# A change to a kernel

A Trainium2 kernel in Tile. Each change is traced through the code before it is run; then its result is given, and at the end why.

## The inputs

From the reference program:

~~~python
D_MODEL = 1024
BATCH = 1
SEQ = 512
DEPTH = 2
A_HEAD_DIM = 64
A_Q_HEADS = 8
A_KV_HEADS = 2
WINDOW = 128
ROPE_THETA = 10000.0
B_HEADS = 4
B_HEAD_DIM = 128
B_CONV = 4
B_CHUNK = 64
LRU_WIDTH = D_MODEL
LRU_BLOCKS = 4
LRU_CONV = 4
LRU_C = 8.0
D_FF = 4 * D_MODEL
A_Q_W = A_Q_HEADS * A_HEAD_DIM
A_KV_W = A_KV_HEADS * A_HEAD_DIM
B_W = B_HEADS * B_HEAD_DIM
HYB_SPLITS = (A_Q_W, A_KV_W, A_KV_W, 3 * B_W, B_W, B_HEADS, B_HEADS)
HYB_PROJ = A_Q_W + 2 * A_KV_W + 4 * B_W + 2 * B_HEADS
MIX_W = A_Q_W + B_W
N_HYB = (DEPTH + 1) // 2
N_REC = DEPTH // 2
DN_ALPHA = (2 * DEPTH) ** 0.25
DN_BETA = (8 * DEPTH) ** -0.25
LN_EPS = 1e-5
NORM_EPS = 1e-6
HEAD_DIM = 64
A_GROUPS = ((128, 1), (512, 4), (2048, 16))
A_HEADS_PER_GROUP = 4
A_HEADS = A_HEADS_PER_GROUP * len(A_GROUPS)
A_WIDTH = A_HEADS * HEAD_DIM
B_HEADS_2 = D_MODEL // HEAD_DIM
B_WIDTH = B_HEADS_2 * HEAD_DIM
N_A = DEPTH // 2
N_B = DEPTH - N_A
D_FF_2 = 2816
CONV_W = 3
ROPE_DIM = HEAD_DIM // 4
BLK = 128
def setup_inputs(seed=0):
    out = dict(first_inputs(seed))
    for name, value in second_inputs(seed + 1).items():
        if name != "x":
            out[name + "_2"] = value
    return out
def setup_inputs(seed=0):
    import zlib
    import numpy as np
    out = dict(_drawn_inputs(seed))
    spreads = {}
    factors = {'hyb_sinks': 26.336,
     'hyb_a_log': 3.104,
     'hyb_norm_w': 23.337,
     'rec_b_a': 51.386,
     'rec_b_x': 8.0,
     'conv_b_2': 4.932}
    for name, (base, spread) in spreads.items():
        noise = np.random.default_rng([zlib.crc32(name.encode()), seed]).standard_normal(out[name].shape)
        drawn = base * np.exp(spread * noise) if base else spread * noise
        out[name] = __import__('jax').numpy.asarray(drawn.astype(out[name].dtype))
    for name, factor in factors.items():
        out[name] = (out[name] * factor).astype(out[name].dtype)
    return out
~~~

## The kernel

This version passes the check below. Parts that the changes do not touch are left out, as marked.

~~~python
import itertools
from contextlib import ExitStack
import numpy as np
import concourse.bass as bass
import concourse.tile as tile
from concourse import mybir
from concourse._compat import with_exitstack
F32 = mybir.dt.float32
F32R = mybir.dt.float32r
I32 = mybir.dt.int32
AF = mybir.ActivationFunctionType
ALU = mybir.AluOpType
AX = mybir.AxisListType
PSUM = bass.MemoryType.PSUM
P = 128
T = 512
D = 1024
NT = T // P
KT = D // P
ALPHA = 4 ** 0.25
NEG = -1e30
def _consts():
# ... lines 23 to 55 left out
    where, at, parts = {}, 0, []
# ... lines 57 to 64 left out
_CONST, _WHERE = _consts()
def bcast(ap, shape):
    return ap.to_broadcast(shape)
def drain(gen):
    for _ in gen:
        pass
def weave(*parts):
    live = [[g, n, 0] for g, n in parts]
    while live:
        p = min(live, key=lambda q: (q[2] + 1) / q[1])
        p[2] += 1
        if next(p[0], p) is p:
            live.remove(p)
def chain_of(*gens):
    for g in gens:
        yield from g
class Core:
    def __init__(self, ctx, tc, a, out):
        self.tc, self.nc, self.a, self.out = tc, tc.nc, a, out
        pool = lambda name, bufs=1, **k: ctx.enter_context(tc.tile_pool(name=name, bufs=bufs, **k))
# ... lines 85 to 90 left out
        self.cst = self.cp.tile([P, _CONST.shape[1]], F32, name="cst")
        nid = _WHERE["ident"][1]
        nc.sync.dma_start(self.cst[:, :nid], a["const"][:, :nid])
        self.ones = self.cp.tile([P, P], F32, name="ones")
        nc.vector.memset(self.ones, 1.0)
        self.identr = self.cp.tile([16, 16], F32R, name="identr")
        nc.scalar.activation(self.identr, self.cst[:16, :16], AF.Copy)
        self.sel2 = self.cp.tile([48, 16], F32R, name="sel2")
        nc.vector.memset(self.sel2.bitcast(F32), 0.0)
        for at in (0, 32):
            nc.scalar.activation(self.sel2[at:at + 16], self.cst[:16, :16], AF.Copy)
        self.mhalf = self.cp.tile([P, 4], F32, name="mhalf")
        nc.vector.memset(self.mhalf, -0.5)
        self.x = self.cp.tile([P, NT, D], F32, name="x")
        self.n = 0
        self.pend, self.mids, self.lst = [], [], {}
    def consts(self, part):
        at = _WHERE["ident"][1], sum(_WHERE["qs"]), _CONST.shape[1]
        sl = slice(at[part], at[part + 1])
        self.nc.sync.dma_start(self.cst[:, sl], self.a["const"][:, sl])
    def c(self, name):
        at, n = _WHERE[name]
        return self.cst[:, at:at + n]
    def big(self, dt=F32, name="b"):
        return self.bp.tile([P, 512], dt, tag="b", name=name, bufs=30)
    def tmp(self, name="r", dt=F32, tag="r"):
        bufs = {"r": 4, "pr": 5, "pT": 2}[tag]
        return self.bp.tile([P, 512], dt, tag=tag, name=name, bufs=bufs)
    def ps(self, tag="mm"):
        bufs = {"acc": 4, "mm": 2, "tp": 2}[tag]
        return self.pp.tile([P, 512], F32, tag=tag, name=tag, bufs=bufs)
    def small(self, n, name, bufs=2, p=P):
        return self.wk.tile([P, n], F32, tag=name, name=name, bufs=bufs)[:p]
    def later(self, fn, keep=2):
        self.pend.append(fn)
        while len(self.pend) > keep:
            self.pend.pop(0)()
    def flush(self):
        self.mid()
        while self.pend:
            self.pend.pop(0)()
    def split(self, src, hi, lo):
        nc = self.nc
        nc.scalar.activation(hi, src, AF.Copy)
        nc.vector.tensor_tensor(lo, src, hi.bitcast(F32), op=ALU.subtract)
    def wtiles(self, ap, gain=None, ahead=0):
        _, kn, n = ap.shape
        W = 1040
        step = W // n
        out = []
        for s in range(0, kn, step):
            k = min(step, kn - s)
            m = k * n
            raw = self.wp.tile([P, W], F32, tag="raw", name="raw", bufs=3)
            hi = self.wp.tile([P, W], F32R, tag="whi", name="whi", bufs=5)
            lo = self.wp.tile([P, W], F32R, tag="wlo", name="wlo", bufs=5)
# ... lines 147 to 158 left out
    def wview(self, w):
        return w.rearrange("(k p) n -> p k n", p=P)
    def gemm_a(self, *args, **kw):
        drain(self.gemm_a_it(*args, **kw))
    def gemm_b(self, *args, **kw):
        drain(self.gemm_b_it(*args, **kw))
# ... lines 165 to 173 left out
                o = self.ps("mm")[:m]
# ... lines 175 to 184 left out
            outs += [(i, self.ps("acc")[:min(P, n - i * P)], cb, ws) for i in range((n + P - 1) // P)]
# ... lines 186 to 194 left out
    def mm3t(self, o, w, x, start, stop):
        nc = self.nc
        nc.tensor.matmul(o, w[0], x[0], start=start, stop=False)
        nc.tensor.matmul(o, w[0], x[1], start=False, stop=False)
        nc.tensor.matmul(o, w[1], x[0], start=False, stop=stop)
    def mm3(self, o, x, w, start, stop):
        nc = self.nc
        nc.tensor.matmul(o, x[0], w[0], start=start, stop=False)
        nc.tensor.matmul(o, x[0], w[1], start=False, stop=False)
        nc.tensor.matmul(o, x[1], w[0], start=False, stop=stop)
    def gemm_b_it(self, w, k0, kn, c0, n, lhs, cb, tok_outer=False, gain=None, early=False):
        nc = self.nc
        wv = self.wview(w)
        kc = 1040 // n
        few = n <= 260
        pss = {}
        def mm(tt, k, h, l):
            if tt not in pss:
                pss[tt] = self.ps("mm" if few else "acc")
            xh, xl = lhs(k, tt)
            o = pss[tt][:, :n]
            nc.tensor.matmul(o, xh, h, start=k == 0, stop=False)
            nc.tensor.matmul(o, xh, l, start=False, stop=False)
            nc.tensor.matmul(o, xl, h, start=False, stop=k == kn - 1)
        nk = 0 if few else kn if not tok_outer else max(0, kn - 4 * kc)
# ... lines 220 to 229 left out
        for tt in range(NT):
# ... lines 231 to 235 left out
    def new_xt(self):
        self.xh = self.bp.tile([P, KT, T], F32R, tag="xh", name="xh", bufs=1)
        self.xl = self.bp.tile([P, KT, T], F32R, tag="xl", name="xl", bufs=1)
        return [(self.xh[:, k], self.xl[:, k]) for k in range(KT)]
    def to_xt(self, src, tt):
        nc = self.nc
        for g in range(2):
            pt = self.ps(("tp", "mm")[g])
            for k in range(4):
                nc.tensor.transpose(pt[:, k * P:(k + 1) * P], src[g][:, k * P:(k + 1) * P], self.c("ident"))
            pv = pt.rearrange("p (k t) -> p k t", k=4)
            sl = (slice(None), slice(4 * g, 4 * g + 4), slice(tt * P, (tt + 1) * P))
            self.split(pv, self.xh[sl], self.xl[sl])
    def to_ot(self, src):
        nc = self.nc
        pt = self.ps("tp")
        for k in range(4):
            nc.tensor.transpose(pt[:, k * P:(k + 1) * P], src[:, k * P:(k + 1) * P], self.c("ident"))
        hi, lo = self.big(F32R, "oth"), self.big(F32R, "otl")
        self.split(pt, hi, lo)
        v = lambda t: t.rearrange("p (k t) -> p k t", k=4)
        return v(hi), v(lo)
    def row_bcast(self, ap1, n, name, bufs=1):
        t = self.wk.tile([P, n], F32, tag=name, name=name, bufs=bufs)
        self.nc.sync.dma_start(t, bass.AP(tensor=ap1.tensor, offset=ap1.offset, ap=[[0, P], [1, n]]))
        return t
    def load_params(self):
# ... lines 263 to 269 left out
        self.pat, at = {}, 0
        for name, aps in names.items():
            self.pat[name] = at
            for ap in aps:
                v = ap.rearrange("(r p) -> r p", p=P) if len(ap.shape) == 1 else ap.rearrange("j (r p) -> (j r) p", p=P)
                s = 0
                while s < v.shape[0]:
                    m = min(v.shape[0] - s, P - at % P)
                    self.nc.sync.dma_start(self.prow[at % P:at % P + m, at // P], v[s:s + m])
                    at += m
                    s += m
        self.prows = at
    def turn_params(self):
        self.pcol = self.cp.tile([P, self.prows], F32, name="pcol")
        pt = self.ps("tp")
        for i in range(0, self.prows, P):
            n = min(P, self.prows - i)
            self.nc.tensor.transpose(pt[:, i:i + n], self.prow[:n, i // P], self.c("ident")[:n, :n])
        self.nc.scalar.activation(self.pcol, pt[:, :self.prows], AF.Copy)
    def row_gain(self, i):
        at = self.pat["gain"] + i * KT
        return self.pcol[:, at:at + KT]
    def params(self, name):
        return self.pcol[:, self.pat[name]:]
    def softplus(self, o, x, shape):
        nc = self.nc
        p, n = shape
        t = self.tmp("sp", tag="pr").rearrange("p (i n) -> p i n", i=4)
        ab, z, w, w2 = (t[:p, i, :n] for i in range(4))
        nc.scalar.activation(ab, x, AF.Abs)
        nc.scalar.activation(z, ab, AF.Exp, scale=-1.0)
        nc.vector.tensor_scalar(w, z, 2.0, None, op0=ALU.add)
        nc.vector.reciprocal(w, w)
        nc.vector.tensor_tensor(w, z, w, op=ALU.mult)
        nc.vector.tensor_tensor(w2, w, w, op=ALU.mult)
        terms = 9
        nc.vector.tensor_scalar(z, w2, 2.0 / (2 * terms - 1), 2.0 / (2 * terms - 3), op0=ALU.mult, op1=ALU.add)
        for t in range(terms - 3, -1, -1):
            nc.vector.tensor_tensor(z, z, w2, op=ALU.mult)
            nc.vector.tensor_scalar(z, z, 2.0 / (2 * t + 1), None, op0=ALU.add)
        nc.vector.tensor_tensor(z, z, w, op=ALU.mult)
        nc.vector.scalar_tensor_tensor(o, x, 0.0, z, op0=ALU.max, op1=ALU.add)
    def rstd(self, v, n, eps):
        self.nc.gpsimd.tensor_scalar(v, v, eps, None, op0=ALU.add)
        self.nc.gpsimd.tensor_tensor(v, v, self.mhalf[:, :n], op=ALU.pow)
    def layer_norm(self, tt, h, g, b):
        nc = self.nc
        hs = [slice(i * 512, i * 512 + 512) for i in range(2)]
        if h == 0:
            self.lst[tt] = self.small(12, "st", NT)
        st = self.lst[tt]
        nc.vector.bn_stats(st[:, 6 * h:6 * h + 6], self.x[:, tt, hs[h]])
        if h == 0:
            return
        mv = self.small(2, "mv")
        nc.vector.bn_aggr(mv, st)
        self.rstd(mv[:, 1:2], 1, 1e-5)
        self.mid()
        for i in hs:
            x = self.x[:, tt, i]
            nc.vector.scalar_tensor_tensor(x, x, mv[:, 0:1], g[:, i], op0=ALU.subtract, op1=ALU.mult)
            nc.vector.scalar_tensor_tensor(x, x, mv[:, 1:2], b[:, i], op0=ALU.mult, op1=ALU.add)
    def ln_next(self, g1, b1):
        g = self.row_bcast(g1, D, "bg")
        b = self.row_bcast(b1, D, "bb")
        xt = self.new_xt()
        def done(tt, h):
            self.layer_norm(tt, h, g, b)
            if h == 1:
                self.later(lambda: self.to_xt(self.halves(self.x[:, tt]), tt))
        return xt, done
    def load_x(self, tt):
        xv = self.a["x"].rearrange("b (t p) d -> p (b t) d", p=P)
        self.nc.sync.dma_start(self.x[:, tt], xv[:, tt])
    def add_residual(self, tt, n0, ps, alpha):
        x = self.x[:, tt, n0:n0 + ps.shape[1]]
        if alpha is None:
            self.nc.vector.tensor_tensor(x, ps, x, op=ALU.add)
        else:
            self.nc.vector.scalar_tensor_tensor(x, x, alpha, ps, op0=ALU.mult, op1=ALU.add)
    def mlp(self, l, xt, after):
# ... lines 351 to 353 left out
        G = 8
        for g in range(4):
            hs = []
            def relu2(i, ps):
                r = self.tmp("r")
                nc.scalar.activation(r, ps, AF.Relu)
                nc.vector.tensor_tensor(r, r, r, op=ALU.mult)
                hi, lo = self.big(F32R, "hh"), self.big(F32R, "hl")
                self.split(r, hi, lo)
                hs.append((hi, lo))
            n = 512 if g == 0 else 0
            if n:
                self.lead(xt, (w1, 0, 256, relu2), (w1, 256, 256, relu2))
            self.gemm_a(w1, g * G * P + n, G * P - n, xt, relu2)
            lhs = lambda k, tt: tuple(h[:, tt * P:(tt + 1) * P] for h in hs[k])
            last = g == 3
            if last:
                nxt, done = after()
            for nh in range(2):
                def cb(tt, ps):
                    self.add_residual(tt, nh * 512, ps, ALPHA if g == 0 else None)
                    if last:
                        done(tt, nh)
                self.gemm_b(w2, g * G, G, nh * 512, 512, lhs, cb, tok_outer=last and nh == 1)
        return nxt
    def out_proj(self, w, k0, kn, lhs, done, alpha=None):
        for nh in range(2):
            def cb(tt, ps):
                self.add_residual(tt, nh * 512, ps, alpha)
                done(tt, nh)
            self.gemm_b(w, k0, kn, nh * 512, 512, lhs, cb, tok_outer=nh == 1)
# ... lines 385 to 403 left out
        pt = self.ps("tp")
# ... lines 405 to 414 left out
    def hybrid(self, after):
# ... lines 416 to 421 left out
        kT = self.big(name="kT")
        va = self.big(name="va")
        vav = va.rearrange("p (t d) -> p t d", d=P)
        def kv_cb(tt, ps):
            nc.scalar.activation(vav[:, tt], ps[:, P:], AF.Copy)
            kr = self.tmp("kr")
            v = kr[:, :P].rearrange("p (h f d) -> p h f d", f=2, d=32)
            self.rope_full(ps[:, :P], 2, tt, lambda f: v[:, :, f])
            def turn():
                pt = self.ps("tp")
                nc.tensor.transpose(pt[:, :P], kr[:, :P], ident)
                nc.scalar.activation(kT[:, tt * P:(tt + 1) * P], pt[:, :P], AF.Copy)
            self.later(turn, 1)
# ... lines 435 to 437 left out
        for tt in range(1, NT):
# ... lines 439 to 444 left out
        self.load_params()
        for tt in range(NT):
            self.to_xt(self.halves(self.x[:, tt]), tt)
            next(kv)
        qTs = {}
        def q_cb(tt, ps):
            qr = self.tmp("qr")
# ... lines 452 to 454 left out
            sn = bcast(self.c("sina")[:, None, None, tt * 32:(tt + 1) * 32], [P, 2, 4, 32])
            for f, op in ((0, ALU.subtract), (1, ALU.add)):
                t = self.tmp("rt")
                tv = t.rearrange("p (f s j d) -> p f s j d", f=2, s=2, d=32)
                nc.vector.tensor_tensor(tv[:, 0], src[:, :, :, f], cs, op=ALU.mult)
                nc.vector.tensor_tensor(tv[:, 1], src[:, :, :, 1 - f], sn, op=ALU.mult)
                nc.gpsimd.tensor_tensor(v[:, :, :, f], tv[:, 0], tv[:, 1], op=op)
            def turn():
                pt = self.ps("tp")
                for j in range(4):
                    nc.tensor.transpose(pt[:, j * P:(j + 1) * P], qr[:, j * P:(j + 1) * P], ident)
                qT = self.big(name="qT")
                nc.scalar.activation(qT, pt, AF.Copy)
                qTs[tt] = qT.rearrange("p (j t) -> p j t", t=P)
            self.later(turn, 1)
        self.gemm_b(w_in, 0, KT, 0, 512, lhs, q_cb, tok_outer=True)
        self.flush()
        self.turn_params()
        cw = self.params("hyb")
        self.consts(1)
        oT = {}
        pr = {}
        stat = {}
        def scores(n):
            nk = 1 if n == 0 else 2
            mask = self.c("msw")[:, P:] if n == 0 else self.c("msw")
            mx, nm, es = self.small(8, "mx"), self.small(8, "nm"), self.small(8, "es")
            stat[n] = nm, es
            for j in range(4):
                ps = self.ps("acc")
                pv = ps.rearrange("p (s k) -> p s k", s=2)
                b = self.tmp("pr", tag="pr")
                pr[n, j] = b.rearrange("p (s k) -> p s k", s=2)
                for s in range(2):
                    h = slice(s * 64, s * 64 + 64)
                    nc.tensor.matmul(pv[:, s, :nk * P], qTs[n][h, j], kT[h, (n + 1 - nk) * P:(n + 1) * P],
                                     start=True, stop=True)
                    c = s * 4 + j
                    nc.vector.tensor_tensor_reduce(pr[n, j][:, s, :nk * P], pv[:, s, :nk * P], mask, 0.125, NEG,
                                                   op0=ALU.add, op1=ALU.max, accum_out=mx[:, c:c + 1])
                yield
            nc.vector.tensor_tensor(mx, mx, sinks, op=ALU.max)
            nc.vector.tensor_scalar(nm, mx, -1.0, None, op0=ALU.mult)
            nc.vector.tensor_tensor(es, sinks, nm, op=ALU.add)
            nc.scalar.activation(es, es, AF.Exp)
        def values(n):
            nk = 1 if n == 0 else 2
            nm, es = stat[n]
            rs = self.small(8, "rs")
            po = self.ps("acc")
            for j in range(4):
                p = pr[n, j]
                for s in range(2):
                    c = s * 4 + j
                    nc.scalar.activation(p[:, s, :nk * P], p[:, s, :nk * P], AF.Exp, bias=nm[:, c:c + 1],
                                         accum_out=rs[:, c:c + 1])
                pT = self.p_transposed([p[:, s, b * P:(b + 1) * P] for s in range(2) for b in range(nk)])
                for s in range(2):
                    c = s * 4 + j
                    for kb in range(nk):
                        nc.tensor.matmul(po[:, c * 64:(c + 1) * 64], pT[:, s * nk + kb],
                                         vav[:, n + 1 - nk + kb, s * 64:(s + 1) * 64], start=kb == 0, stop=kb == nk - 1)
                yield
            nc.vector.tensor_tensor(rs, rs, es, op=ALU.add)
            nc.vector.reciprocal(rs, rs)
            o = self.tmp("oa")
            nc.vector.tensor_tensor(o.rearrange("p (h d) -> p h d", d=64), po.rearrange("p (h d) -> p h d", d=64),
                                    bcast(rs[:, :, None], [P, 8, 64]), op=ALU.mult)
            oT[n, 0] = self.to_ot(o)
            yield
        def window():
            for n in range(NT + 1):
                if n < NT:
                    yield from scores(n)
                if n:
                    yield from values(n - 1)
        ys = {}
        pn = self.ps("acc")
        def conv_cb(base):
            def cb(i, ps):
# ... lines 535 to 553 left out
        nc.scalar.activation(r8, r8, AF.Exp, scale=-0.5)
# ... lines 555 to 586 left out
        zs = {}
        ba = self.wk.tile([P, NT, 8], F32, tag="ba", name="ba", bufs=1)
# ... lines 589 to 609 left out
        def attn_out():
            for n0 in range(0, D, 256):
                def cb(tt, ps):
                    self.add_residual(tt, n0, ps, ALPHA)
                yield from self.gemm_b_it(wo, 0, 4, n0, 256, lambda k, tt: tuple(t[:, k] for t in oT[tt, 0]), cb)
        h4 = lambda t: t.rearrange("p (h k) -> p h k", h=4)
        m4 = lambda name: bcast(self.c(name)[:, None, :], [P, 4, P])
        u, qk, kt, egl = {}, {}, {}, {}
        sa = self.bp.tile([P, KT, T], F32, tag="xh", name="seta", bufs=1)
        sb = self.bp.tile([P, KT, T], F32, tag="xl", name="setb", bufs=1)
# ... lines 620 to 622 left out
        def pair(tt):
# ... lines 624 to 643 left out
            pd = self.ps("acc")
# ... lines 645 to 647 left out
            pd = self.ps("acc")
# ... lines 649 to 651 left out
            pd = self.ps("acc")
# ... lines 653 to 655 left out
            pk = self.ps("acc")
# ... lines 657 to 659 left out
            pk = self.ps("acc")
# ... lines 661 to 666 left out
            e = self.wk.tile([P, 4, 2], F32, tag="egl", name="egl", bufs=NT)
# ... lines 668 to 672 left out
            for h in range(4):
                nc.tensor.transpose(pt[:, h * P:(h + 1) * P], h4(tm)[:, h], ident)
            nc.scalar.activation(um, pt, AF.Copy)
            for n in range(1, 6):
                b = 1 << n
                odd, even = (lambda t, o=o: t.rearrange("p (m q) -> p m q", q=2 * b)[:, :, o:o + b] for o in (b, 0))
                yield
                nc.gpsimd.tensor_tensor(h4(al), h4(dec), m4(f"lev{n}"), op=ALU.mult)
                py = self.ps("acc")
                for h in range(4):
                    nc.tensor.matmul(h4(py)[:, h], h4(al)[:, h], h4(um)[:, h], start=True, stop=True)
                nc.scalar.activation(odd(y), odd(py), AF.Copy)
                yield
                p1 = self.ps("acc")
                for h in range(4):
                    nc.tensor.matmul(h4(p1)[:, h], h4(tm)[:, h], h4(y)[:, h], start=True, stop=True)
                nc.vector.tensor_tensor(odd(um), odd(um), odd(p1), op=ALU.subtract)
                if n < 5:
                    pt = self.ps("tp")
                    for h in range(4):
                        nc.tensor.transpose(pt[:, h * P:(h + 1) * P], h4(um)[:, h], ident)
                    nc.scalar.activation(even(tm), even(pt), AF.Copy)
            yield
            pu = self.ps("acc")
            for h in range(4):
                nc.tensor.matmul(h4(pu)[:, h], h4(um)[:, h], h4(vb)[:, h], start=True, stop=True)
            nc.scalar.activation(vb, pu, AF.Copy)
            u[tt] = h4(vb)
            pu = self.ps("acc")
            for h in range(4):
                nc.tensor.matmul(h4(pu)[:, h], h4(kb)[:, h], h4(um)[:, h], start=True, stop=True)
            for h in range(4):
                cp[h % 2](ys[4 + h][:, cs], h4(pu)[:, h])
            yield
        S = None
        st = [h4(self.tmp("st", tag="pr")) for _ in range(4)]
        def chain(tt):
            nonlocal S
            po = self.ps("mm")
            for s in range(2):
                yield
                r = slice(s * 64, s * 64 + 64)
                rc = slice(tt * P + s * 64, tt * P + s * 64 + 64)
                last = tt == NT - 1 and s == 1
                if S is None:
                    vn = u[tt]
                else:
                    pw = self.ps("acc")
                    for h in range(4):
                        nc.tensor.matmul(h4(pw)[r, h], ys[4 + h][:, rc], S[:, h], start=True, stop=True)
                    vn = st[2 + s]
                    nc.vector.tensor_tensor(vn[r], u[tt][r], h4(pw)[r], op=ALU.subtract)
                if not last:
                    pS = self.ps("acc")
                    for h in range(4):
                        nc.tensor.matmul(h4(pS)[:, h], kt[tt][r, h], vn[r, h], start=True, stop=True)
                    s2 = st[s]
                    if S is None:
                        nc.vector.tensor_copy(s2, h4(pS))
                    else:
                        nc.vector.tensor_tensor(s2, S, bcast(egl[tt][:, :, s:s + 1], [P, 4, P]), op=ALU.mult)
                        nc.vector.tensor_tensor(s2, s2, h4(pS), op=ALU.add)
                if S is not None:
                    for h in range(4):
                        nc.tensor.matmul(h4(po)[r, h], ys[h][:, rc], S[:, h], start=h == 0, stop=False)
                for h in range(4):
                    nc.tensor.matmul(h4(po)[r, h], qk[tt][r, h, r], vn[r, h], start=S is None and h == 0, stop=h == 3)
                if not last:
                    S = s2
            o = self.tmp("ob")
            sq = self.tmp("sq")
            nc.scalar.activation(o, po, AF.Copy)
            nc.vector.tensor_tensor(sq, o, o, op=ALU.mult)
            ms = self.small(4, "ms")
            nc.vector.tensor_reduce(ms, h4(sq), axis=AX.X, op=ALU.add)
            nc.gpsimd.tensor_scalar(ms, ms, 1.0 / P, None, op0=ALU.mult)
            self.rstd(ms, 4, 1e-6)
            nc.vector.tensor_tensor(h4(o), h4(o), bcast(ms[:, :, None], [P, 4, P]), op=ALU.mult)
            nc.vector.tensor_tensor(o, o, zs[tt], op=ALU.mult)
            oT[tt, 1] = self.to_ot(o)
        def together(*gens):
            gens = list(gens)
            while gens:
                for g in list(gens):
                    if next(g, 0) == 0:
                        gens.remove(g)
                yield
        weave((together(pair(0), pair(1)), 14), (attn_out(), 16))
        weave((together(pair(2), pair(3)), 14), (chain_of(chain(0), chain(1)), 4))
        nxt, done = after()
        ws = [self.wtiles(self.wview(wo)[:, k:k + 2, n:n + 512]) for n in (0, 512) for k in (4, 6)]
        def delta_out():
            for tt in range(NT):
                for nh in range(2):
                    ps = self.ps("mm")
                    for k in range(4):
                        self.mm3(ps, tuple(t[:, k] for t in oT[tt, 1]), ws[2 * nh + k // 2][k % 2], k == 0, k == 3)
                    self.add_residual(tt, nh * 512, ps, None)
                    done(tt, nh)
                    if tt < 2:
                        yield
# ... lines 774 to 791 left out
        xs, xp, gates, hs, hh = {}, {}, {}, {}, {}
        def conv(f, ps):
            y = self.big(name="xr")
            w = lambda t: pc[:, t * 8 + f:t * 8 + f + 1]
            nc.scalar.activation(y, ps, AF.Identity, scale=w(3), bias=pc[:, 32 + f:33 + f])
            for s in range(1, 4):
                nc.vector.scalar_tensor_tensor(y[:, s:], ps[:, :T - s], w(3 - s), y[:, s:], op0=ALU.mult, op1=ALU.add)
            hi, lo = self.big(F32R, "xrh"), self.big(F32R, "xrl")
            self.split(y, hi, lo)
            xs[f], xp[f] = y, (hi, lo)
        def gate_map(b, g, v):
            def run(ws):
                for i in range(2):
                    f = 2 * b + i
                    ps = self.ps("acc")
                    for k in range(2):
                        self.mm3t(ps, [w[:, i * P:(i + 1) * P] for w in ws[k]], xp[2 * b + k], k == 0, k == 1)
                    t = self.big(name="gt")
                    nc.scalar.activation(t, ps, AF.Tanh, scale=0.5, bias=pc[:, 40 + 8 * g + f:41 + 8 * g + f])
                    gates[g, f] = t
            return v[:, 2 * b:2 * b + 2], run
# ... lines 813 to 829 left out
        def gate(f, ps):
            g = self.tmp("ge")
            nc.scalar.activation(g, ps, AF.Gelu_apprx_tanh)
            nc.vector.tensor_tensor(g, hh[f], g, op=ALU.mult)
            hi, lo = self.big(F32R, "rh"), self.big(F32R, "rl")
            self.split(g, hi, lo)
            hs[f] = (hi, lo)
        wv = self.wview(w_in)
        def product(c0, cb):
            def run(ws):
                for i in range(2):
                    o = self.ps("mm")
                    for k in range(KT):
                        self.mm3t(o, [w[:, i * P:(i + 1) * P] for w in ws[k]], xt[k], k == 0, k == KT - 1)
                    cb(c0 // P % KT + i, o)
            return wv[:, :, c0:c0 + 256], run
        def maps(b):
            return [gate_map(b, 0, wav), gate_map(b, 1, wxv)]
# ... lines 848 to 862 left out
    def rstd2(self, st):
        o = st[:, :1]
        self.nc.gpsimd.tensor_scalar(o, o, st[:, 1:2], 1e-6, op0=ALU.add, op1=ALU.add)
        self.nc.gpsimd.tensor_tensor(o, o, self.mhalf[:, :1], op=ALU.pow)
        return o
    def halves(self, t):
        return [t[:, :512], t[:, 512:]]
    def norm_to_xt(self, tt):
# ... lines 871 to 875 left out
        r = self.rstd2(st)
        def scale():
            y = [self.big(name="y") for _ in range(2)]
            for h, src in enumerate(halves):
                nc.scalar.activation(y[h], src, AF.Copy, scale=r)
            self.later(lambda: self.to_xt(y, tt), 1)
        self.mids.append(scale)
    def mid(self):
        while self.mids:
            self.mids.pop(0)()
    def mix_out(self, w, kn, lhs, g, done):
        nc = self.nc
        ts = {}
        sts = {}
        for nh in range(2):
            def cb(tt, ps):
                self.norm_half(tt, nh, ps, g, ts, sts)
                if nh == 1:
                    done(tt)
            self.gemm_b(w, 0, kn, nh * 512, 512, lhs, cb, tok_outer=nh == 1)
    def norm_half(self, tt, nh, src, g, ts, sts, into=None):
        nc = self.nc
        sl = slice(nh * 512, nh * 512 + 512)
# ... lines 899 to 911 left out
    def conv_ffn(self, l, xt, g, done):
        nc = self.nc
        a = self.a
        F = 2816
# ... lines 916 to 918 left out
        acc = {}
        ts, sts = {}, {}
        groups = [(0, 6), (6, 8), (14, 8)]
        def conv(f, ps):
            y = self.tmp("cy", tag="pr")
            w = lambda t: pc[:, t * 44 + f:t * 44 + f + 1]
            nc.scalar.activation(y, ps, AF.Identity, scale=w(2), bias=w(3))
            for s in range(1, 3):
                nc.vector.scalar_tensor_tensor(y[:, s:], ps[:, :T - s], w(2 - s), y[:, s:], op0=ALU.mult, op1=ALU.add)
            return y
# ... lines 929 to 932 left out
                def gate_cb(i, ps):
                    y = conv(g0 + c + i, ps)
                    nc.scalar.activation(y, y, AF.Gelu_apprx_tanh)
                    gate[i] = y
                def val_cb(i, ps):
                    y = conv(22 + g0 + c + i, ps)
                    nc.vector.tensor_tensor(y, y, gate[i], op=ALU.mult)
                    hi, lo = self.big(F32R, "hh"), self.big(F32R, "hl")
                    self.split(y, hi, lo)
                    hs[c + i] = (hi, lo)
# ... lines 943 to 951 left out
                def cb(tt, ps):
                    if g0 == 0:
                        acc[tt, nh] = self.big(name="fa")
                        nc.vector.tensor_copy(acc[tt, nh], ps)
                        return
                    f = acc[tt, nh]
                    nc.vector.tensor_tensor(f, ps, f, op=ALU.add)
                    if last:
                        self.norm_half(tt, nh, f, g, ts, sts, f)
                        if nh == 1:
                            done(tt)
                self.gemm_b(w2, g0, gn, nh * 512, 512, lhs, cb, tok_outer=last and nh == 1)
    def dilated(self, xt):
# ... lines 965 to 970 left out
        MX, LS, O, qkT, v, pr, turns = {}, {}, {}, {}, {}, {}, []
        for g in range(3):
            MX[g], LS[g] = self.small(16, f"dm{g}", 1), self.small(16, f"dl{g}", 1)
        def gemm(g, i, cb):
            lhs = lambda k, tt: tuple(perm[g](h)[:, tt] for h in xt[k])
            return self.gemm_b_it(w, 0, KT, i * 768 + g * 256, 256, lhs, cb, gain=self.row_gain(0))
        def qk(g):
            t = {}
            def q_cb(tt, ps):
                t[tt] = self.big(name="qk")
                nc.scalar.activation(t[tt][:, :256], ps, AF.Copy)
            def k_cb(tt, ps):
                nc.scalar.activation(t[tt][:, 256:], ps, AF.Copy)
                x = t[tt].rearrange("p (h d) -> p h d", d=64)[:, :, :16].rearrange("p h (f d) -> p h f d", f=2)
                at = (min(g, 1) * 4 + tt) * 8
                cs = bcast(self.c("cosd")[:, None, None, at:at + 8], [P, 8, 2, 8])
                sn = bcast(self.c("sind")[:, None, None, at:at + 8], [P, 8, 2, 8])
                u = self.small(256, "ru")
                uc, us = (u[:, i * P:(i + 1) * P].rearrange("p (h f d) -> p h f d", f=2, d=8) for i in range(2))
                nc.vector.tensor_tensor(uc, x, cs, op=ALU.mult)
                nc.gpsimd.tensor_tensor(us, x, sn, op=ALU.mult)
                nc.gpsimd.tensor_tensor(x[:, :, 0], uc[:, :, 0], us[:, :, 1], op=ALU.subtract)
                nc.gpsimd.tensor_tensor(x[:, :, 1], uc[:, :, 1], us[:, :, 0], op=ALU.add)
                def turn():
                    pt = self.ps("tp")
                    for i in range(4):
                        nc.tensor.transpose(pt[:, i * P:(i + 1) * P], t[tt][:, i * P:(i + 1) * P], ident)
                    o = self.big(name="qkT")
                    nc.scalar.activation(o, pt, AF.Copy)
                    qkT[g, tt] = o.rearrange("p (i t) -> p i t", i=4)
                turns.append(turn)
                if len(turns) > 2:
                    turns.pop(0)()
            q, k = gemm(g, 0, q_cb), gemm(g, 1, k_cb)
            if g == 0:
# ... lines 1006 to 1008 left out
            yield from k
        def values(g):
            v[g] = [self.big(name="v") for _ in range(2)]
            def v_cb(tt, ps):
                nc.scalar.activation(v[g][tt // 2][:, tt % 2 * 256:tt % 2 * 256 + 256], ps, AF.Copy)
            yield from gemm(g, 2, v_cb)
        def scores(g):
            for tt in range(NT):
                while (g, tt) not in qkT:
                    turns.pop(0)()
                nb = 2 if g == 0 and tt > 0 else 1
                nm = self.small(4, "dnm")
                for j in range(2):
                    if g == 0 or j == 0:
                        ps = self.ps("acc")
                        pt = self.big(name="pr")
                    for s in range(2):
                        h = 2 * j + s
                        r = slice(s * 64, s * 64 + 64)
                        at = (s if g == 0 else h) * P * (2 if g == 0 else 1)
                        for b in range(nb):
                            nc.tensor.matmul(ps[:, at + b * P:at + (b + 1) * P], qkT[g, tt][r, j],
                                             qkT[g, tt - nb + 1 + b][r, 2 + j], start=True, stop=True)
                        pr[g, tt, h] = pt[:, at:at + nb * P]
                        mask = self.c("mg2") if g == 2 else self.c("mdil")[:, (2 - nb) * P:]
                        c = tt * 4 + h
                        nc.vector.tensor_tensor_reduce(pr[g, tt, h], ps[:, at:at + nb * P], mask, 0.125, NEG,
                                                       op0=ALU.add, op1=ALU.max, accum_out=MX[g][:, c:c + 1])
                    yield
                nc.vector.tensor_scalar(nm, MX[g][:, tt * 4:tt * 4 + 4], -1.0, None, op0=ALU.mult)
                for h in range(4):
                    c = tt * 4 + h
                    nc.scalar.activation(pr[g, tt, h], pr[g, tt, h], AF.Exp, bias=nm[:, h:h + 1],
                                         accum_out=LS[g][:, c:c + 1])
        def pv(g):
            O[g] = [self.big(name="do") for _ in range(2)]
            for tt in range(NT):
                nb = 2 if g == 0 and tt > 0 else 1
                po = self.ps("acc")
                blocks = [(h, b) for h in range(4) for b in range(nb)]
                for q in range(0, len(blocks), 4):
                    pT = self.p_transposed([pr[g, tt, h][:, b * P:(b + 1) * P] for h, b in blocks[q:q + 4]])
                    for i, (h, b) in enumerate(blocks[q:q + 4]):
                        vt = tt - nb + 1 + b
                        nc.tensor.matmul(po[:, h * 64:(h + 1) * 64], pT[:, i],
                                         v[g][vt // 2][:, vt % 2 * 256 + h * 64:vt % 2 * 256 + h * 64 + 64],
                                         start=b == 0, stop=b == nb - 1)
                    yield
                nc.scalar.activation(O[g][tt // 2][:, tt % 2 * 256:tt % 2 * 256 + 256], po[:, :256], AF.Copy)
        drain(qk(0))
        weave((scores(0), 8), (qk(1), 8))
        weave((scores(1), 8), (qk(2), 8))
        weave((scores(2), 8), (chain_of(values(0), values(1)), 8))
        wt = [self.tmp("dw", tag="pr")[:4] for _ in range(3)]
        ls = [self.tmp("dl", tag=t)[:4] for t in ("pr", "pr", "r")]
        for src, dst in ((MX, wt), (LS, ls)):
            for g in range(3):
                pt = self.ps("tp")
                for tt in range(NT):
                    nc.tensor.transpose(pt[:4, tt * P:(tt + 1) * P], src[g][:, tt * 4:tt * 4 + 4], ident)
                nc.scalar.activation(perm[g](dst[g]), pt[:4].rearrange("p (t l) -> p t l", t=4), AF.Copy)
        m0 = self.tmp("m0")[:4]
        nc.vector.tensor_tensor(m0, wt[0], wt[1], op=ALU.max)
        nc.vector.tensor_tensor(m0, m0, wt[2], op=ALU.max)
        for g in range(3):
            nc.vector.tensor_tensor(wt[g], wt[g], m0, op=ALU.subtract)
            nc.scalar.activation(wt[g], wt[g], AF.Exp)
            nc.vector.tensor_tensor(ls[g], ls[g], wt[g], op=ALU.mult)
# ... lines 1077 to 1085 left out
            pt = self.ps("mm")
# ... lines 1087 to 1103 left out
    def gain(self, l, i, tag):
        return self.row_bcast(self.a["norm_gains_2"][l, i], D, tag)
# ... lines 1106 to 1135 left out
        def q_cb(p):
            def cb(i, ps):
                for s in range(2):
                    r, o = (slice(x * 64, x * 64 + 64) for x in (s, 1 - s))
                    Q[p, s] = self.big(F32R, "fq")
                    nc.scalar.activation(Q[p, s][r], ps[r], AF.Copy)
                    nc.vector.tensor_tensor(Q[p, s][o], ps[r], Q[p, s][r].bitcast(F32), op=ALU.subtract)
            return cb
        def k_cb(p):
            def cb(i, ps):
                KL[p] = self.big(F32R, "fkl")
                for s in range(2):
                    r, o = (slice(x * 64, x * 64 + 64) for x in (s, 1 - s))
                    K[p, s] = self.big(F32R, "fk")
                    nc.scalar.activation(K[p, s][r], ps[r], AF.Copy)
                    nc.scalar.activation(K[p, s][o], ps[r], AF.Copy)
                    nc.vector.tensor_tensor(KL[p][r], ps[r], K[p, s][r].bitcast(F32), op=ALU.subtract)
            return cb
        def qk(p):
            yield from self.gemm_a_it(wq, p * P, P, xt, q_cb(p), 128, gq, 4)
            yield from self.gemm_a_it(wk, p * P, P, xt, k_cb(p), 128, gkv, 4)
        def vals(c):
            v[c] = [self.big(name="v") for _ in range(2)]
            def v_cb(tt, ps):
                nc.scalar.activation(v[c][tt // 2][:, tt % 2 * 256:tt % 2 * 256 + 256], ps, AF.Copy)
            yield from self.gemm_b_it(wk, 0, KT, D + c * 256, 256, lhs, v_cb, gain=gkv)
        oT, pr, rss, pos = {}, {}, {}, {}
# ... lines 1163 to 1165 left out
            pb = self.ps("acc")
# ... lines 1167 to 1175 left out
                ps = self.ps("acc")
# ... lines 1177 to 1213 left out
        def heads():
            yield from scores(0)
            for h in range(16):
                if h < 15:
                    yield from scores(h + 1)
                yield from values(h)
# ... lines 1220 to 1236 left out
        def ln_rms():
            g = self.row_bcast(a["ln2_g"][1], D, "bg")
            b = self.row_bcast(a["ln2_b"][1], D, "bb")
            xt = self.new_xt()
            def done(tt, h):
                self.layer_norm(tt, h, g, b)
                if h == 1:
                    self.norm_to_xt(tt)
            return xt, done
# ... lines 1246 to 1255 left out
                def done(tt):
                    if not nxt:
                        nxt.append(self.new_xt())
                    self.norm_to_xt(tt)
# ... lines 1260 to 1263 left out
                def store(tt):
                    for h in range(2):
                        sl = slice(h * 512, h * 512 + 512)
                        nc.sync.dma_start(ov[:, tt, sl], self.x[:, tt, sl])
                self.conv_ffn(l, xt, g3, store)
@with_exitstack
def tile_blocks(ctx: ExitStack, tc: tile.TileContext, a: dict, out: bass.AP):
    Core(ctx, tc, a, out).run()
_INS = ['x', 'hyb_w_in', 'hyb_sinks', 'hyb_conv_w', 'hyb_a_log', 'hyb_dt_bias', 'hyb_norm_w', 'hyb_w_out',
# ... lines 1273 to 1276 left out
_OUT = (1, T, D)
def kernel(**inputs):
# ... lines 1279 to 1282 left out
    for name in _INS + ["const"]:
        v = _CONST if name == "const" else np.ascontiguousarray(inputs[name])
        arrays[f"in_{name}_dram"] = v
        args[name] = nc.dram_tensor(f"in_{name}_dram", v.shape, mybir.dt.from_np(v.dtype), kind="ExternalInput").ap()
    out = nc.dram_tensor("out_0_dram", _OUT, F32, kind="ExternalOutput").ap()
# ... lines 1288 to 1292 left out
~~~

## The check

Each version is built for the chip and then run in the instruction-level simulator with its race detector on. The run must end, and the outputs must be finite and agree with the reference within bounds. A version can fail by a data race, a semaphore race, a deadlock, NaN or inf, wrong values, a read of memory that it has not written, or a refusal by the build. The simulator fills memory that was never written with NaN and refuses most reads of bytes that still belong to an earlier tile. Tile gives a tile its slot at its first write; tiles of one tag take their slots in the order in which the code first writes them, while other ready work may be reordered; a deadlock over slots is found when the kernel is built.

## Change 1, to the kernel above

~~~diff
--- before.py
+++ after.py
@@ -312,7 +312,7 @@
     def rstd(self, v, n, eps):
         self.nc.gpsimd.tensor_scalar(v, v, eps, None, op0=ALU.add)
         self.nc.gpsimd.tensor_tensor(v, v, self.mhalf[:, :n], op=ALU.pow)
-    def layer_norm(self, tt, h, g, b):
+    def layer_norm(self, tt, h, g, b, share=False):
         nc = self.nc
         hs = [slice(i * 512, i * 512 + 512) for i in range(2)]
         if h == 0:
@@ -325,6 +325,14 @@
         nc.vector.bn_aggr(mv, st)
         self.rstd(mv[:, 1:2], 1, 1e-5)
         self.mid()
+        if share and tt < 3:
+            nc.vector.scalar_tensor_tensor(mv[:, 0:1], mv[:, 0:1], -1.0, mv[:, 1:2], op0=ALU.mult, op1=ALU.mult)
+            for i in hs:
+                x = self.x[:, tt, i]
+                nc.scalar.activation(x, x, AF.Identity, scale=mv[:, 1:2], bias=mv[:, 0:1])
+                nc.vector.tensor_tensor(x, x, g[:, i], op=ALU.mult)
+                nc.gpsimd.tensor_tensor(x, x, b[:, i], op=ALU.add)
+            return
         for i in hs:
             x = self.x[:, tt, i]
             nc.vector.scalar_tensor_tensor(x, x, mv[:, 0:1], g[:, i], op0=ALU.subtract, op1=ALU.mult)
@@ -334,7 +342,7 @@
         b = self.row_bcast(b1, D, "bb")
         xt = self.new_xt()
         def done(tt, h):
-            self.layer_norm(tt, h, g, b)
+            self.layer_norm(tt, h, g, b, True)
             if h == 1:
                 self.later(lambda: self.to_xt(self.halves(self.x[:, tt]), tt))
         return xt, done
@@ -489,6 +497,7 @@
                     h = slice(s * 64, s * 64 + 64)
                     nc.tensor.matmul(pv[:, s, :nk * P], qTs[n][h, j], kT[h, (n + 1 - nk) * P:(n + 1) * P],
                                      start=True, stop=True)
+                for s in range(2):
                     c = s * 4 + j
                     nc.vector.tensor_tensor_reduce(pr[n, j][:, s, :nk * P], pv[:, s, :nk * P], mask, 0.125, NEG,
                                                    op0=ALU.add, op1=ALU.max, accum_out=mx[:, c:c + 1])
@@ -708,30 +717,33 @@
         st = [h4(self.tmp("st", tag="pr")) for _ in range(4)]
         def chain(tt):
             nonlocal S
-            po = self.ps("mm")
+            po = self.ps("acc")
+            hv = [slice(0, 2), slice(2, 4)]
             for s in range(2):
                 yield
                 r = slice(s * 64, s * 64 + 64)
                 rc = slice(tt * P + s * 64, tt * P + s * 64 + 64)
                 last = tt == NT - 1 and s == 1
-                if S is None:
-                    vn = u[tt]
-                else:
-                    pw = self.ps("acc")
-                    for h in range(4):
-                        nc.tensor.matmul(h4(pw)[r, h], ys[4 + h][:, rc], S[:, h], start=True, stop=True)
+                vn = u[tt]
+                if S is not None:
+                    pw = h4(self.ps("acc"))
                     vn = st[2 + s]
-                    nc.vector.tensor_tensor(vn[r], u[tt][r], h4(pw)[r], op=ALU.subtract)
+                    for i in hv:
+                        for h in range(i.start, i.stop):
+                            nc.tensor.matmul(pw[r, h], ys[4 + h][:, rc], S[:, h], start=True, stop=True)
+                        nc.vector.tensor_tensor(vn[r, i], u[tt][r, i], pw[r, i], op=ALU.subtract)
                 if not last:
-                    pS = self.ps("acc")
-                    for h in range(4):
-                        nc.tensor.matmul(h4(pS)[:, h], kt[tt][r, h], vn[r, h], start=True, stop=True)
+                    pS = h4(self.ps("acc"))
                     s2 = st[s]
-                    if S is None:
-                        nc.vector.tensor_copy(s2, h4(pS))
-                    else:
+                    if S is not None:
                         nc.vector.tensor_tensor(s2, S, bcast(egl[tt][:, :, s:s + 1], [P, 4, P]), op=ALU.mult)
-                        nc.vector.tensor_tensor(s2, s2, h4(pS), op=ALU.add)
+                    for i in hv:
+                        for h in range(i.start, i.stop):
+                            nc.tensor.matmul(pS[:, h], kt[tt][r, h], vn[r, h], start=True, stop=True)
+                        if S is None:
+                            nc.vector.tensor_copy(s2[:, i], pS[:, i])
+                        else:
+                            nc.vector.tensor_tensor(s2[:, i], s2[:, i], pS[:, i], op=ALU.add)
                 if S is not None:
                     for h in range(4):
                         nc.tensor.matmul(h4(po)[r, h], ys[h][:, rc], S[:, h], start=h == 0, stop=False)
@@ -739,16 +751,13 @@
                     nc.tensor.matmul(h4(po)[r, h], qk[tt][r, h, r], vn[r, h], start=S is None and h == 0, stop=h == 3)
                 if not last:
                     S = s2
-            o = self.tmp("ob")
-            sq = self.tmp("sq")
-            nc.scalar.activation(o, po, AF.Copy)
-            nc.vector.tensor_tensor(sq, o, o, op=ALU.mult)
+            o, sq = self.tmp("ob"), self.tmp("sq")
+            nc.scalar.activation(sq, po, AF.Square, scale=P ** -0.5)
+            nc.vector.tensor_tensor(o, po, zs[tt], op=ALU.mult)
             ms = self.small(4, "ms")
             nc.vector.tensor_reduce(ms, h4(sq), axis=AX.X, op=ALU.add)
-            nc.gpsimd.tensor_scalar(ms, ms, 1.0 / P, None, op0=ALU.mult)
             self.rstd(ms, 4, 1e-6)
             nc.vector.tensor_tensor(h4(o), h4(o), bcast(ms[:, :, None], [P, 4, P]), op=ALU.mult)
-            nc.vector.tensor_tensor(o, o, zs[tt], op=ALU.mult)
             oT[tt, 1] = self.to_ot(o)
         def together(*gens):
             gens = list(gens)
@@ -1019,20 +1028,23 @@
                 nb = 2 if g == 0 and tt > 0 else 1
                 nm = self.small(4, "dnm")
                 for j in range(2):
+                    if j == 1 and tt < NT - 1 and (g, tt + 1) not in qkT:
+                        turns.pop(0)()
+                    ps = self.ps("acc")
                     if g == 0 or j == 0:
-                        ps = self.ps("acc")
                         pt = self.big(name="pr")
-                    for s in range(2):
-                        h = 2 * j + s
-                        r = slice(s * 64, s * 64 + 64)
-                        at = (s if g == 0 else h) * P * (2 if g == 0 else 1)
+                    at = lambda h: (h % 2 if g == 0 else h) * P * (2 if g == 0 else 1)
+                    for h in (2 * j, 2 * j + 1):
+                        r = slice(h % 2 * 64, h % 2 * 64 + 64)
                         for b in range(nb):
-                            nc.tensor.matmul(ps[:, at + b * P:at + (b + 1) * P], qkT[g, tt][r, j],
-                                             qkT[g, tt - nb + 1 + b][r, 2 + j], start=True, stop=True)
-                        pr[g, tt, h] = pt[:, at:at + nb * P]
+                            o = ps[:, at(h) + b * P:at(h) + (b + 1) * P]
+                            nc.tensor.matmul(o, qkT[g, tt][r, j], qkT[g, tt - nb + 1 + b][r, 2 + j], start=True, stop=True)
+                    for h in (2 * j, 2 * j + 1):
+                        sl = slice(at(h), at(h) + nb * P)
+                        pr[g, tt, h] = pt[:, sl]
                         mask = self.c("mg2") if g == 2 else self.c("mdil")[:, (2 - nb) * P:]
                         c = tt * 4 + h
-                        nc.vector.tensor_tensor_reduce(pr[g, tt, h], ps[:, at:at + nb * P], mask, 0.125, NEG,
+                        nc.vector.tensor_tensor_reduce(pr[g, tt, h], ps[:, sl], mask, 0.125, NEG,
                                                        op0=ALU.add, op1=ALU.max, accum_out=MX[g][:, c:c + 1])
                     yield
                 nc.vector.tensor_scalar(nm, MX[g][:, tt * 4:tt * 4 + 4], -1.0, None, op0=ALU.mult)
~~~

### Trace

1. Hunks in order.
- `layer_norm` gains `share`. The new branch for `tt < 3` touches `mv`, `self.x`, `g` and `b` on VectorE, ScalarE and GpSimd.
- `ln_next` passes `share=True`.
- hybrid `scores`: the `s` loop is split, so both matmuls into `pv` (tag "acc") come before both reduces.
- `chain`: `po` moves from tag "mm" to "acc". `pw` and `pS` are handled in head pairs `hv`.
- `chain` tail: `sq` comes from a Square of `po`, `o = po * zs`, and the GpSimd scale is removed.
- dilated `scores`: an early `turns.pop(0)()`, a new `ps` for every `j`, and both heads' matmuls before the reduces.

2. Does the shared branch keep the arithmetic? `mv[:,0:1]` becomes `-mean * rstd`. The activation gives `x*rstd - mean*rstd`, then `*g`, then `+b`. The old form was `((x-mean)*g)*rstd + b`, the same up to rounding. `mv` is written by `bn_aggr` and `rstd` before the new read. GpSimd's operands `x` and `b` are both SBUF. `self.mid()` still runs before the `return`. `ln_rms` keeps the default `share=False`. This hunk is sound.

3. The hybrid score matmuls, before the change. For `s = 0`, `h = slice(0,64)`; for `s = 1`, `h = slice(64,128)`. Both `qTs[n][h, j]` and `kT[h, ...]` start at partition 0 and then at partition 64. The Trainium skill, "TensorE: Matmul & The Clock Gate", states that the row tile position comes from where the operands start in SBUF, so these are row tiles (0,·) and (64,·). Outputs are `pv[:, 0, :nk*P]` (columns 0–127 for n=0, 0–255 later) and `pv[:, 1, :nk*P]` (columns 256–383, or 256–511). Both lie in one `[P, 512]` fp32 tile: 2048 bytes per partition, one bank, all 128 partitions. In the old order the VectorE reduce of `pv[:, 0]` was written between the two matmuls. Tile serializes same-bank accesses of two engines, so matmul s=1 waited on reduce s=0, which waited on the completion of matmul s=0.

4. After the change, what orders the two writes? The loop for n=0, j=0 now writes matmul (rows 0–63 → columns 0–127) directly followed by matmul (rows 64–127 → columns 256–383). The reduces come only in the added second `for s in range(2):`. No instruction of another engine touches `ps` between the two matmuls, and they write disjoint bytes. Tile gives two TensorE instructions queue order only. The Trainium skill, "PSUM — Partial Sum Buffer", states that different row tiles cannot access one bank at the same time and that software must synchronize them. It records error 1004 for two such writes into one bank × quadrant. The TensorE page adds that matmuls in distinct row groups run concurrently, starting a few ns apart, so program order of start and end does not keep them from overlapping. The same pair recurs for n=1, j=2 (256 columns each) and for n=3, j=3: sixteen pairs in all. This is an unordered bank conflict on every schedule.

5. Does `po` in "acc" exhaust the 4 slots? Within `chain`, `po` is first written after `pw` and `pS` of s=0. Its lifetime spans one `yield`. At s=1, `pw` and `pS` take two more slots, and the s=0 pair has been released by its VectorE readers. The peak is `po`, `pw`, `pS`, which is 3. The printed part of `pair` reads each "acc" tile (`py`, `p1`, `pu`) before its next `yield`. Other tags' users such as `delta_out` take "mm". Lines 624–672 of `pair` and 774 onward are left out. The printed lines show no cycle over slots.

6. Are the chain's matmuls still apart across row tiles?
- `pw[r, h]`: operands `ys[4+h][:, rc]` and `S[:, h]` span 128 partitions, one row position.
- `pS[:, h]`: all four heads use rows `r`, and each `s` has its own tile.
- `po`: the unchanged `ys[h]` matmuls span the full array, and the `qk[tt][r, h, r]` matmuls write partitions `r`. These are different quadrants for s=0 and s=1.

Each `pw` and `pS` matmul is `start=True, stop=True`, so cleared bits cost nothing, and the data of heads 0–1 survives the clears of heads 2–3. For tt=0, s=0, `S is None`: `vn = u[0]`, and `s2[:, 0:2]` then `s2[:, 2:4]` are copied, covering `st[0]`. For s=1, `s2 = st[1]` is written whole by the `egl` multiply before the adds. For tt=3, s=1, `pS` is skipped. No fault appears here.

7. The chain tail. `Square` with `scale=P ** -0.5` yields `po²/128`, and its sum per head is the mean square, which replaces the removed `1.0 / P` multiply. `o = po * zs * rstd` commutes with the old order. `tensor_tensor(o, po, zs[tt])` has one PSUM input. ScalarE and VectorE both read `po`'s bank, a two-engine pair that Tile serializes. The values are preserved.

8. The early `turns.pop(0)()` in dilated. `k_cb` pops when `len(turns) > 2`, so after `drain(qk(0))` the list holds (0,2) and (0,3). In `scores(0)`: tt=0, j=1 finds (0,1) present; tt=1, j=1 pops the head if (0,2) is missing; tt=2 likewise for (0,3). For g=1, `qk(1)` is drained by the first `weave`, so any missing (1,tt+1) is still in the list and the pop never meets an empty list. A pop only runs a turn whose source `t[tt]` has been written. The `at` lambda and `pt` give the same columns as before: h·128 for g≥1, and (h%2)·256 for g=0.

9. The dilated score matmuls. For j=0, h=0 uses `r = slice(0,64)` and h=1 uses `slice(64,128)`, both into one `ps` bank. For g=0, tt=1 the columns are 0–255 and 256–511; for g=1, j=1 they are 256–383 and 384–511. The reduce that stood between them has moved to the second loop. This is the same conflict as in step 4, met later in the program. The extra `ps` per `j` is read by its reduces before the `yield`.

10. Weighing. Steps 2 and 5–8 leave values, first writes and slots intact as far as the printed lines go. Steps 4 and 9 each remove the only wait between two TensorE writes from different row tiles into one PSUM bank. The hybrid `scores(0)`, j=0 pair is met first and occurs on every schedule. A slot deadlock through the unseen part of `pair` is possible but unsupported. The forecast is a PSUM bank conflict reported as a data race, with a pass remaining possible if the detector treats in-order matmuls as ordered.

Verdict before the run: it fails with a data race (chance of passing: 30 in 100).

### Result

The version failed with a data race.

~~~text
PsumBankConflict: PSUM bank conflict (core 0): PE WRITE(acc_539) and the earlier PE WRITE(acc_539) both use PSUM bank 4, partitions 0-31, and nothing orders them: the earlier instruction is PE instruction #241 and engine PE is only synchronized with PE instructions through #209. PSUM collision: two Tensor Engine matmuls from different row tiles (stationary operands at SBUF partitions 0 and 64, tiling mode 64x128) write the same PSUM bank quadrant (partitions 0-127 and 0-127) without ordering. The PE array runs different row tiles of one tiling mode concurrently; on trn2 this is NRT error 1004 (PSUM_COLLISION) at 4 or more fp32 columns per matmul and silently wrong sums at 1-2 columns.
Prior Instruction I-541 :  PE Matmult out=[dt.float32@acc_539_set:[[512, 128], [1, 128]]] in=[dt.float32@kT_85_set:[[512, 64], [1, 128]], dt.float32@qT_436_set:[[512, 64], [1, 128]]] start_tensor_calc=True stop_tensor_calc=True tile_size=(64, 128) tile_position=(0, 0) 
Current Instruction I-542 :  PE Matmult out=[dt.float32@acc_539_set+256:[[512, 128], [1, 128]]] in=[dt.float32@kT_85_set+32768:[[512, 64], [1, 128]], dt.float32@qT_436_set+32768:[[512, 64], [1, 128]]] start_tensor_calc=True stop_tensor_calc=True tile_size=(64, 128) tile_position=(64, 0)  update:S[PE_49]+=2
~~~

## Trying a fix

Step 4 found this fault: I-541 (row tile 0, from column 0) and I-542 (row tile 64, offset 256) are its first hybrid pair, both in acc_539, bank 4. Step 9 names the dilated twin. Each row tile needs its own bank, keeping both matmuls ahead of the reduces.

~~~diff
--- before.py
+++ after.py
@@ -490,15 +490,14 @@
             stat[n] = nm, es
             for j in range(4):
-                ps = self.ps("acc")
-                pv = ps.rearrange("p (s k) -> p s k", s=2)
+                pv = [self.ps("acc") for _ in range(2)]
                 b = self.tmp("pr", tag="pr")
                 pr[n, j] = b.rearrange("p (s k) -> p s k", s=2)
                 for s in range(2):
                     h = slice(s * 64, s * 64 + 64)
-                    nc.tensor.matmul(pv[:, s, :nk * P], qTs[n][h, j], kT[h, (n + 1 - nk) * P:(n + 1) * P],
+                    nc.tensor.matmul(pv[s][:, :nk * P], qTs[n][h, j], kT[h, (n + 1 - nk) * P:(n + 1) * P],
                                      start=True, stop=True)
                 for s in range(2):
                     c = s * 4 + j
-                    nc.vector.tensor_tensor_reduce(pr[n, j][:, s, :nk * P], pv[:, s, :nk * P], mask, 0.125, NEG,
+                    nc.vector.tensor_tensor_reduce(pr[n, j][:, s, :nk * P], pv[s][:, :nk * P], mask, 0.125, NEG,
                                                    op0=ALU.add, op1=ALU.max, accum_out=mx[:, c:c + 1])
                 yield
@@ -1031,5 +1030,5 @@
                     if j == 1 and tt < NT - 1 and (g, tt + 1) not in qkT:
                         turns.pop(0)()
-                    ps = self.ps("acc")
+                    ps = [self.ps("acc") for _ in range(2)]
                     if g == 0 or j == 0:
                         pt = self.big(name="pr")
@@ -1038,5 +1037,5 @@
                         r = slice(h % 2 * 64, h % 2 * 64 + 64)
                         for b in range(nb):
-                            o = ps[:, at(h) + b * P:at(h) + (b + 1) * P]
+                            o = ps[h % 2][:, at(h) + b * P:at(h) + (b + 1) * P]
                             nc.tensor.matmul(o, qkT[g, tt][r, j], qkT[g, tt - nb + 1 + b][r, 2 + j], start=True, stop=True)
                     for h in (2 * j, 2 * j + 1):
@@ -1045,5 +1044,5 @@
                         mask = self.c("mg2") if g == 2 else self.c("mdil")[:, (2 - nb) * P:]
                         c = tt * 4 + h
-                        nc.vector.tensor_tensor_reduce(pr[g, tt, h], ps[:, sl], mask, 0.125, NEG,
+                        nc.vector.tensor_tensor_reduce(pr[g, tt, h], ps[h % 2][:, sl], mask, 0.125, NEG,
                                                        op0=ALU.add, op1=ALU.max, accum_out=MX[g][:, c:c + 1])
                     yield
~~~

Every pair now writes two live acc tiles, hence two banks, and a slot returns only after its VectorE reduce. The new cost is one more acc slot per pair: two for the scores, likely three of four with pn held. Both are read before the yield, so no slot cycle appears in the printed lines. A deadlock through left-out holders, or a later fault in the chain hunk that this one hid, remains possible. Chance of passing: 85 in 100.

The patched version passed the check.

The run confirms the cure: each row tile writes its own bank, and the patched version passed (not run on a chip). Both matmuls still precede the reduces. The patch gives up no part of the change, only one more "acc" slot per pair. The forecast's "likely three of four with pn held" guesses at left-out lines; the pass shows no deadlock, not that count. The dilated edit was never tested alone.

## Why change 1 failed

The rule is in the Trainium skill, "PSUM — Partial Sum Buffer": TensorE writes from different row tiles of one tiling mode must not meet unsynchronized in one bank and quadrant. Before the change, the VectorE reduce between the two matmuls kept them apart, since Tile orders two engines on one bank. At 128 or more columns per matmul a chip would be harmed too, by the skill page (not run on a chip).

The trace in hindsight. Step 4 decided it and named the reported pair, with the right columns. Step 6 has one false phrase: the `ys[h]` matmuls do not "span the full array"; they use 128 rows and 64 columns, since `rc` and `r` are 64 wide. Its quadrant finding stands.

The results settle two doubts of step 10: the detector does not accept queue order across row tiles of one tiling mode in one bank and quadrant, and the build found no slot deadlock. The conflict of step 9 was not reported; the patched version does not have it. Step 5 is inexact: neither lines 624–672 nor the lines from 774 on are all left out. Among lines 624–672 the printed `pair` takes five more "acc" tiles (`pd` three times, `pk` twice) whose readers are not printed, so it does not show each "acc" tile read before the next `yield`. Step 5 thus rested on left-out lines of `pair`, step 8 on left-out lines of `qk` and `gemm_b_it`.

To carry over. When a change moves a PSUM reader out from between two matmuls, compare the start partitions of their SBUF operands: if they differ (0 and 64 here), both matmuls run in one tiling mode (64x128 here) and the two outputs share a quadrant of one bank, each row tile needs its own PSUM tile, or a wait or an explicit drain between the writes.
